# A change to a kernel

A Trainium2 kernel in Tile for eight cores. Each change is traced through the code before it is run; then its result is given, and at the end why.

## The inputs

From the reference program:

~~~python
D_MODEL = 1024
BATCH = 1
SEQ = 1024
DEPTH = 2
GRID_W = 64
CTX_LEN = 256
N_MIXERS = 4
MIX_CONV = 0
MIX_POOL = 1
MIX_MLA = 2
MIX_CHUNK = 3
BRANCH = D_MODEL
EPS = 1e-6
CONV_WIDTH = 31
POOL_WINDOWS = (2, 4, 8, 16)
POOL_GROUP = BRANCH // len(POOL_WINDOWS)
MLA_HEADS = D_MODEL // 128
MLA_NOPE = 128
MLA_ROPE = 64
MLA_V = 128
MLA_Q_RANK = 3 * D_MODEL // 8
MLA_KV_RANK = D_MODEL // 4
MLA_KVC = MLA_KV_RANK + MLA_ROPE
MLA_SCALE = (MLA_NOPE + MLA_ROPE) ** -0.5
ROPE_THETA = 10000.0
Q_BLOCK = 128
CHUNK = 128
CHUNK_GROUPS = 8
CHUNK_GC = BRANCH // CHUNK_GROUPS
kernel_name = 'hybrid_interleaved_diffusion_block'
_drawn_inputs = setup_float32
def setup_float32(seed: int = 0) -> dict:
    key = jax.random.key(0)
    ks = iter(jax.random.split(key, 40))
    def nrm(shape, s):
        return jax.random.normal(next(ks), shape, jnp.float32) * s
    nA, nB, nC, nD = (_n_layers_of(k) for k in range(N_MIXERS))
    D, E = D_MODEL, BRANCH
    HQK = MLA_HEADS * (MLA_NOPE + MLA_ROPE)
    HKV = MLA_HEADS * (MLA_NOPE + MLA_V)
    HV = MLA_HEADS * MLA_V
    return {
        'x': nrm((BATCH, SEQ, D), 1.0),
        'c': nrm((BATCH, D), 1.0),
        'ctx': nrm((BATCH, CTX_LEN, D), 1.0),
        'c_ctx': nrm((D,), 1.0),
        'norm_g': 1.0 + nrm((DEPTH, D), 0.05),
        'w_mod': nrm((DEPTH, D, 3 * D), 0.5 * D ** -0.5),
        'b_mod': nrm((DEPTH, 3 * D), 0.01),
        'cv_w_in': nrm((nA, D, 3 * E), D ** -0.5),
        'cv_dw': nrm((nA, CONV_WIDTH, E), CONV_WIDTH ** -0.5),
        'cv_db': nrm((nA, E), 0.01),
        'cv_ln_g': 1.0 + nrm((nA, E), 0.05),
        'cv_ln_b': nrm((nA, E), 0.01),
        'cv_w_out': nrm((nA, E, D), E ** -0.5),
        'pl_w_in': nrm((nB, D, 2 * E), D ** -0.5),
        'pl_w_grp': nrm((nB, len(POOL_WINDOWS), POOL_GROUP, POOL_GROUP), POOL_GROUP ** -0.5),
        'pl_scale': 1.0 + nrm((nB, E), 0.05),
        'pl_w_out': nrm((nB, E, D), E ** -0.5),
        'ml_w_in': nrm((nC, D, MLA_KVC + MLA_Q_RANK + HV), D ** -0.5),
        'ml_q_norm': 1.0 + nrm((nC, MLA_Q_RANK), 0.05),
        'ml_kv_norm': 1.0 + nrm((nC, MLA_KV_RANK), 0.05),
        'ml_w_uq': nrm((nC, MLA_Q_RANK, HQK), MLA_Q_RANK ** -0.5),
        'ml_w_ukv': nrm((nC, MLA_KV_RANK, HKV), MLA_KV_RANK ** -0.5),
        'ml_nope_norm': 1.0 + nrm((nC, 2, MLA_NOPE), 0.05),
        'ml_rope_norm': 1.0 + nrm((nC, 2, MLA_ROPE), 0.05),
        'ml_w_out': nrm((nC, HV, D), HV ** -0.5),
        'ch_w_in': nrm((nD, D, 3 * E), D ** -0.5),
        'ch_ln_g': 1.0 + nrm((nD, E), 0.05),
        'ch_ln_b': nrm((nD, E), 0.01),
        'ch_w_s': nrm((nD, CHUNK_GROUPS, CHUNK, CHUNK), CHUNK ** -0.5),
        'ch_b_s': 1.0 + nrm((nD, CHUNK, CHUNK_GROUPS), 0.05),
        'ch_w_out': nrm((nD, E, D), E ** -0.5),
    }
def setup_float32(seed=0):
    import zlib
    import numpy as np
    out = dict(_drawn_inputs(seed))
    spreads = {}
    factors = {'norm_g': 3.738,
     'b_mod': 6.801,
     'cv_db': 8.0,
     'cv_ln_g': 8.0,
     'cv_ln_b': 33.185,
     'pl_scale': 6.262}
    for name, (base, spread) in spreads.items():
        noise = np.random.default_rng([zlib.crc32(name.encode()), seed]).standard_normal(out[name].shape)
        drawn = base * np.exp(spread * noise) if base else spread * noise
        out[name] = jnp.asarray(drawn.astype(out[name].dtype))
    for name, factor in factors.items():
        out[name] = (out[name] * factor).astype(out[name].dtype)
    return out
def setup_inputs():
    return {k: jnp.asarray(v).astype(jnp.bfloat16) for k, v in setup_float32(0).items()}
~~~

## The kernel

This version passes the check below.

~~~python
import numpy as np
import ml_dtypes
import concourse.bass as bass
from concourse import mybir
from concourse.libnrt import PhysicalAddress, get_dma_mask_from_physical, logical_to_physical_core_id
BF = mybir.dt.bfloat16
F32 = mybir.dt.float32
ACT = mybir.ActivationFunctionType
ALU = mybir.AluOpType
AX = ("core_a", "core_b", "hbm")
EPS = 1e-6
P = 128
H = 144
def input_shard_spec():
    return {
        "x": (None, AX, None),
        "w_mod": (None, None, AX),
        "b_mod": (None, AX),
        "cv_dw": (None, None, AX),
        "cv_db": (None, AX),
    }
def _consts():
    bf = ml_dtypes.bfloat16
    cm = np.zeros((P, 256), np.float32)
    cm[:, :P] = np.eye(P)
    cm[np.arange(P), P + np.arange(P) % 32] = 1
    L = 1024
    tab = np.zeros((8, P, 544), np.float32)
    for core in range(8):
        t = core * P + np.arange(P)
        for g in range(4):
            h = 1 << g
            tab[core, :, g * P:(g + 1) * P] = 1.0 / (np.minimum(t + h, L) - np.maximum(t - h, 0))
        for w in range(2):
            i = core * P - 8 + 16 * w + np.arange(P)
            tab[core, :, 512 + w] = (i >= 0) & (i < L)
        for i in range(8):
            if core > 0:
                tab[core, (core - 1) * 16 + 8 + i, 514 + i] = 1
            if core < 7:
                tab[core, (core + 1) * 16 + i, 522 + i] = 1
    return cm.astype(bf), tab.reshape(8 * P, 544).astype(bf)
def kernel(tc, ins, outs):
    nc = tc.nc
    out = outs[0]
    cm_np, tab_np = _consts()
    cm_d = nc.inline_tensor(cm_np, name="cmask")
    tab_d = nc.inline_tensor(tab_np, name="ctab")
    G8 = [list(range(8))]
    V, S, T, PL = nc.vector, nc.scalar, nc.tensor, nc.gpsimd
    dma = nc.sync.dma_start
    dma2 = nc.scalar.dma_start
    pools = [tc.tile_pool(name="sb", bufs=1), tc.tile_pool(name="ps", bufs=8, space=bass.MemoryType.PSUM)]
    sb, pp = [p.__enter__() for p in pools]
    def st(shape, dt=BF, name=None, tag=None):
        return sb.tile(shape, dt, name=name, tag=tag or name)
    def ps(dt=F32, name="psb"):
        return pp.tile([P, 512 if dt == F32 else 1024], dt, name=name, tag="ps")
    def after(a, b, sync=False):
        cls = mybir.DependencyClass.Sync if sync else mybir.DependencyClass.NoSync
        tc.add_manual_dep(a.ins, b.ins.name, mybir.DependencyInfo(cls, mybir.DependencyReason.DATA), reason="order")
        return a
    vra = st([30, P], BF, "vra")
    cm = st([P, 256], BF, "cm")
    xo = st([P, 1024], BF, "xo")
    wm = [st([P, 8, 384], BF, f"wm{i}") for i in range(2)]
    wmr = [ins["w_mod"][i].rearrange("(k p) n -> p k n", p=P) for i in range(2)]
    dma(out=xo[:], in_=ins["x"][0])
    dma(out=cm[:], in_=cm_d[:, :])
    dma(out=wm[0][:], in_=wmr[0])
    ident = cm[:, 0:P]
    mask = cm[:, P:P + 32]
    ones = st([P, P], BF, "ones")
    V.memset(ones[:], 1.0)
    onesf = st([P, P], F32, "onesf")
    PL.memset(onesf[:], 1.0)
    nhalf = st([P, 2], F32, "nhalf")
    V.memset(nhalf[:], -0.5)
    warm = st([P, 1], BF, "warm")
    S.activation(warm[:], ones[:, 0:1], ACT.Silu)
    dma2(out=vra[0:8, :], in_=ins["c"][0].rearrange("(k p) -> k p", p=P))
    dma2(out=vra[8:24, :], in_=ins["norm_g"][:, :].rearrange("a (k p) -> (a k) p", p=P))
    dma2(out=vra[24:30, :], in_=ins["b_mod"][:, :].rearrange("a (m p) -> (a m) p", p=P))
    xe = st([16, 1024], BF, "xe")
    pid = nc.sync.partition_id()
    w0 = st([P, 8, 3, P], BF, "w0")
    wi = ins["cv_w_in"][0].rearrange("(k p) n -> p k n", p=P)
    def load_w0(j):
        return dma(out=w0[:, :, j, :], in_=wi[:, :, bass.ds(pid * P + j * 1024, P)])
    load_w0(1)
    dma(out=xe[0:8, :], in_=ins["x"][0, 0:8, :])
    dma(out=xe[8:16, :], in_=ins["x"][0, 120:128, :])
    vrb = st([32, P], BF, "vrb")
    PL.memset(vrb[:], 0.0)
    dwr = st([31, P], BF, "dwr")
    dma(out=dwr[:], in_=ins["cv_dw"][0])
    dma(out=vrb[0:8, :], in_=ins["cv_ln_g"][0].rearrange("(k p) -> k p", p=P))
    dma(out=vrb[8:16, :], in_=ins["cv_ln_b"][0].rearrange("(k p) -> k p", p=P))
    dma(out=vrb[24:25, :], in_=ins["cv_db"][:, :])
    marks = st([P, 16], BF, "marks")
    nmark = [0]
    def mark():
        n = nmark[0]
        nmark[0] += 1
        return after(PL.memset(marks[0:1, n:n + 1], 0.0), cc.last_trigger)
    xg = [st([P, 8, 2, P], BF, f"xg{i}") for i in range(4)]
    modg = [st([P, 8, 3], F32, f"modg{i}") for i in range(2)]
    edg = st([P, 1024], BF, "edg")
    sgr = st([P, 8, H], BF, "sgr")
    yrx = st([P, 8, H + 4], BF, "yrx")
    V.memset(yrx[:], 1.0)
    yr = yrx[:, :, 2:H + 2]
    shared = xg + modg + [edg, sgr, yrx]
    ctx = tc.collective(replica_groups=G8, shared_outs=[t[:] for t in shared], sems=len(shared) + 4)
    cc = ctx.__enter__()
    sem = {id(t): s for t, s in zip(shared, cc.sems)}
    fsem = cc.sems[len(shared):]
    def gather(dst, src, pat):
        inc = cc.remote_dma_broadcast_einops(dst[:], src, remote_sem=sem[id(dst)], repeat=pat)
        cc.wait_inc(sem[id(dst)], inc, acquire=[dst[:]])
        return mark()
    def a2a(dst, src_tile):
        src = src_tile[:]
        src = bass.AP(src.tensor, src.offset, [list(src.ap[0]), [P, 8], [1, H]])
        view = dst[:, :, 2:H + 2] if dst is yrx else dst[:]
        inc = cc.remote_dma_broadcast_einops(view, src, remote_sem=sem[id(dst)],
                                             rearrange="R p S f -> S p R f")
        cc.wait_inc(sem[id(dst)], inc, acquire=[dst[:]])
        return mark()
    def spin(n, src, dep=None, w=512):
        pj = ps(F32, "pj")
        for _ in range(n):
            r = T.matmul(pj[:, 0:w], ident, src, start=True, stop=True)
            if dep is not None:
                after(r, dep)
        return r
    ss2 = st([P, 2], F32, "ss2")
    ssx = st([P, 1], F32, "ssx")
    junk = st([P, 512], BF, "junk")
    junk2 = st([P, 512], BF, "junk2")
    S.activation(junk[:], xo[:, 0:512], ACT.Square, accum_out=ss2[:, 0:1])
    V.scalar_tensor_tensor(junk2[:], xo[:, 512:1024], 1.0, xo[:, 512:1024], ALU.mult, ALU.mult, accum_out=ss2[:, 1:2])
    V.tensor_tensor(ssx[:], ss2[:, 0:1], ss2[:, 1:2], ALU.add)
    rx = st([P, 1], F32, "rx")
    V.tensor_scalar(rx[:], ssx[:], 1.0 / 1024, EPS, ALU.mult, ALU.add)
    PL.tensor_tensor(rx[:], rx[:], nhalf[:, 0:1], ALU.pow)
    xh = st([P, 1024], BF, "xh")
    xs = st([P, 8, P], BF, "xs")
    def send_x(i):
        c = slice(256 * i, 256 * i + 256)
        V.tensor_scalar(xh[:, c], xo[:, c], rx[:], None, ALU.mult)
        tp = ps(BF, "tp")
        for j in range(2):
            T.transpose(tp[:, j * P:(j + 1) * P], xh[:, (2 * i + j) * P:(2 * i + j + 1) * P], ident)
        (S.copy if i == 1 else V.tensor_copy)(xs[:, 2 * i:2 * i + 2, :].rearrange("p k f -> p (k f)"), tp[:, 0:256])
        return gather(xg[i], xs[:, 2 * i:2 * i + 2, :], "R p k f -> S p R k f")
    cp0 = send_x(0)
    tv = ps(BF, "tv")
    T.transpose(tv[:, 0:30], vra[:, :], ident[0:30, 0:30])
    vec = st([P, 30], F32, "vec")
    V.tensor_copy(vec[:], tv[:, 0:30])
    sc_ = st([P, 8], BF, "silc")
    S.activation(sc_[:], vec[:, 0:8], ACT.Silu)
    mods = [st([P, 3], F32, f"mods{i}") for i in range(2)]
    def mod(i, dep=None):
        pm = ps(F32, "pm")
        for m in range(3):
            for k in range(8):
                r = T.matmul(pm[:, m:m + 1], wm[i][:, k, m * P:(m + 1) * P], sc_[:, k:k + 1], start=k == 0, stop=k == 7)
                if dep is not None:
                    after(r, dep)
        V.tensor_tensor(mods[i][:], pm[:, 0:3], vec[:, 24 + 3 * i:27 + 3 * i], ALU.add)
        gather(modg[i], mods[i][:], "R p m -> S p R m")
    def mod_vec(i, dep=None):
        A = st([P, 8], F32, f"A{i}")
        mg = modg[i][:].rearrange("p r m -> p (r m)")
        a = V.scalar_tensor_tensor(A[:], mg[:, 8:16], 1.0, vec[:, 8 + 8 * i:16 + 8 * i], ALU.add, ALU.mult)
        if dep is not None:
            after(a, dep)
        return A, mg[:, 0:8], mg[:, 16:24]
    mod(0)
    A0, sh0, gt0 = mod_vec(0)
    after(load_w0(0), cp0, True)
    send_x(1)
    send_x(2)
    cp3 = send_x(3)
    after(load_w0(2), cp3, True)
    xT = st([P, 8, H], BF, "xT")
    tp = ps(BF, "tp")
    for k in range(8):
        T.transpose(tp[:, k * P:(k + 1) * P], xo[:, k * P:(k + 1) * P], ident)
    S.copy(xT[:, :, 8:136], tp[:, :].rearrange("p (k f) -> p k f", k=8))
    after(dma(out=wm[1][:], in_=wmr[1]), cp3, True)
    tab = st([P, 544], BF, "tab")
    after(dma(out=tab[:], in_=tab_d[bass.ds(pid * P, P), :]), cp3, True)
    val, sel = tab[:, 512:514], tab[:, 514:530]
    wo0 = st([P, 8, 1024], BF, "wo0")
    wo1 = st([P, 8, 1024], BF, "wo1")
    wpl = st([P, 8, 2048], BF, "wpl")
    wgrp = st([P, 4, 2, 256], BF, "wgrp")
    plsb = st([P, 1024], BF, "plsb")
    wo0r = ins["cv_w_out"][0].rearrange("(k p) n -> p k n", p=P)
    wo1r = ins["pl_w_out"][0].rearrange("(k p) n -> p k n", p=P)
    wplr = ins["pl_w_in"][0].rearrange("(k p) n -> p k n", p=P)
    for hh in range(2):
        s4 = slice(4 * hh, 4 * hh + 4)
        after(dma(out=wo0[:, s4, :], in_=wo0r[:, s4, :]), cp3, True)
    after(dma(out=wgrp[:], in_=ins["pl_w_grp"][0].rearrange("g (c p) n -> p g c n", p=P)), cp3, True)
    after(dma(out=plsb[:], in_=ins["pl_scale"][:, :].broadcast_to([P, 1024])), cp3, True)
    sh0b = st([P, 8], BF, "sh0b")
    V.tensor_copy(sh0b[:], sh0)
    w0s = st([P, 3, 8, P], BF, "w0s")
    def scale_w0(j):
        for k in range(8):
            w = V.tensor_scalar(w0s[:, j, k, :], w0[:, k, j, :], A0[:, k:k + 1], None, ALU.mult)
            if j == 2:
                after(w, bacp)
    bias0 = st([P, 3], F32, "bias0")
    scale_w0(1)
    scale_w0(0)
    onw = st([P, 512], BF, "onw")
    PL.memset(onw[:], 1.0)
    pin = [[ps(F32, "pin") for _ in range(2)] for _ in range(2)]
    def inproj(acc, j, h, i, last=True):
        r = None
        for kk in range(2):
            k = 2 * i + kk
            r = T.matmul(acc[:, :], w0s[:, j, k, :], xg[i][:, 4 * h:4 * h + 4, kk, :], start=k == 0, stop=last and k == 7)
        return r
    def inproj_h(h, i):
        inproj(pin[h][1], 1, h, i)
        r = inproj(pin[h][0], 0, h, i, False)
        if i == 3:
            r = T.matmul(pin[h][0][:, :], dba[:], onw[:], start=False, stop=True)
        return r
    pb0 = ps(F32, "pb0")
    def bias_mm(n, j, dep):
        for k in range(8):
            m = T.matmul(pb0[:, n:n + 1], w0[:, k, j, :], sh0b[:, k:k + 1], start=k == 0, stop=k == 7, skip_group_check=True)
            after(m, dep)
        return m
    for h in range(2):
        pinb = inproj(pin[h][1], 1, h, 0)
    tvb = ps(BF, "tvb")
    after(T.transpose(tvb[:, 0:32], vrb[:, :], ident[0:32, 0:32]), pinb)
    pdw = ps(F32, "pdw")
    for p in range(4):
        for j in range(4):
            m = T.matmul(pdw[32 * p:32 * p + 32, 8 * j:8 * j + 8], dwr[:, 32 * j:32 * j + 32], ident[0:31, p:32:4],
                     start=True, stop=True, tile_position=(0, 32 * p), skip_group_check=True)
            after(m, pinb)
    bias_mm(0, 1, pinb)
    spin(1, xo[:, 0:512], m)
    for h in range(2):
        pin0 = inproj(pin[h][0], 0, h, 0)
    bias_mm(2, 0, pin0)
    for i in (1, 2):
        for h in range(2):
            inproj_h(h, i)
    V.tensor_scalar(bias0[:, 0:1], pb0[:, 0:1], 0.5, None, ALU.mult)
    V.tensor_copy(bias0[:, 2:3], pb0[:, 2:3])
    dba = st([P, P], BF, "dba")
    bacp = V.tensor_scalar(dba[:], ident, bias0[:, 2:3], None, ALU.mult)
    vecb = st([P, 32], F32, "vecb")
    V.tensor_copy(vecb[:], tvb[:, 0:32])
    lng, lnb, db = vecb[:, 0:8], vecb[:, 8:16], vecb[:, 24:25]
    dwt = st([P, 4, 8], BF, "dwt")
    S.copy(dwt[:].rearrange("p j q -> p (j q)"), pdw[:, 0:32])
    w4 = st([P, 4, 8, 32], BF, "w4")
    for j in range(4):
        V.tensor_tensor(w4[:, j], dwt[:, j, :].unsqueeze(2).broadcast_to([P, 8, 32]),
                         mask.unsqueeze(1).broadcast_to([P, 8, 32]), ALU.mult)
    for h in range(2):
        lastab = inproj_h(h, 3)
    scale_w0(2)
    bias_mm(1, 2, lastab)
    V.tensor_copy(bias0[:, 1:2], pb0[:, 1:2])
    YW = 1024 + 32
    y4 = st([P, 4, YW], BF, "y4")
    PL.memset(y4[:, :, 0:16], 0.0)
    PL.memset(y4[:, :, 1024:YW], 0.0)
    th = st([P, 1024], BF, "th")
    yg = st([P, 1024], BF, "yg")
    sgp = st([P, 1024 + 16], BF, "sgp")
    ycp = st([P, 1024 + 16], BF, "ycp")
    for t in (sgp, ycp):
        PL.memset(t[:, 0:8], 0.0)
        PL.memset(t[:, 1032:1040], 0.0)
    for h in range(2):
        sl = slice(512 * h, 512 * h + 512)
        S.activation(th[:, sl], pin[h][1][:, :], ACT.Tanh, scale=0.5, bias=bias0[:, 0:1])
        V.scalar_tensor_tensor(yg[:, sl], th[:, sl], 1.0, pin[h][0][:, :], ALU.add, ALU.mult)
    for h in range(2):
        sl = slice(512 * h, 512 * h + 512)
        n = 0
        for p in range(4):
            for j in range(4):
                eng = (V, V, PL, V, V, S, V, V, PL, V, S, V, (V, PL)[h], V, S, PL)[n]
                n += 1
                o, i_ = y4[32 * p:32 * p + 32, j, 15 - p + 512 * h:15 - p + 512 * h + 512], yg[32 * j:32 * j + 32, sl]
                cpy = (S.copy if eng is S else eng.tensor_copy)(o, i_)
                if eng is S:
                    lastcp = cpy
    pgc = {}
    def gmm(h, ks, dep):
        if h not in pgc:
            pgc[h] = ps(F32, "pgc")
        for k in ks:
            m = T.matmul(pgc[h][:, :], w0s[:, 2, k, :], xg[k // 2][:, 4 * h:4 * h + 4, k % 2, :], start=k == 0, stop=k == 7)
            after(m, dep)
        return m
    def gact(h):
        after(S.activation(sgp[:, 8 + 512 * h:520 + 512 * h], pgc[h][:, :], ACT.Silu, bias=bias0[:, 1:2]), lastcp)
    mod(1, lastab)
    gather(edg, xe[:], "R p f -> S (R p) f")
    gmm(0, range(4), lastab)
    for c0, cn in ((0, 480), (480, 272), (752, 272)):
        pc = ps(F32, "pc")
        for q in range(8):
            for j in range(4):
                lastc = T.matmul(pc[32 * j:32 * j + 32, 0:cn], w4[:, j, q, :], y4[:, j, c0 + 4 * q:c0 + 4 * q + cn],
                                 start=q == 0, stop=q == 7, tile_position=(0, 32 * j))
        if c0 == 480:
            yev = V.tensor_scalar(ycp[:, 8 + c0:8 + c0 + cn], pc[:, 0:cn], 0.5, db, ALU.mult, ALU.add)
        else:
            S.activation(ycp[:, 8 + c0:8 + c0 + cn], pc[:, 0:cn], ACT.Identity, scale=0.5, bias=db)
    evm = a2a(yrx, ycp)
    gmm(0, range(4, 8), lastc)
    gact(0)
    gmm(1, range(4), lastc)
    for g in range(4):
        wg = V.tensor_tensor(wgrp[:, g], wgrp[:, g], plsb[:, 256 * g:256 * g + 256].unsqueeze(1).broadcast_to([P, 2, 256]), ALU.mult)
        after(wg, yev)
    idA, idB = ident, cm[:, 112:128]
    def gram(pq, src, k):
        a, b = src[:, k, 0:P], src[:, k, 16:H]
        T.matmul(pq[:, 0:P], a, a, start=k == 0, stop=k == 7, skip_group_check=True)
        return T.matmul(pq[:, P:H], b, src[:, k, P:H], start=False, stop=k == 7, skip_group_check=True)
    def diag_of(pq, dst):
        V.scalar_tensor_tensor(junk[:, 0:P], pq[:, 0:P], 1.0 / 1024, idA, ALU.mult, ALU.mult, accum_out=dst[:, 0:1])
        V.scalar_tensor_tensor(junk[:, P:H], pq[:, P:H], 1.0 / 1024, idB, ALU.mult, ALU.mult, accum_out=dst[:, 1:2])
    def spread(col, dt, name, dep=None, vdep=None):
        d = st([P, H], dt, name)
        v = V.tensor_scalar(d[:, 0:P], idA, col[:, 0:1], None, ALU.mult)
        if vdep is not None:
            after(v, vdep)
        S.activation(d[:, P:H], idB, ACT.Copy, scale=col[:, 1:2])
        pb = ps(F32, "pb")
        r = T.matmul(pb[:, 0:H], (ones if dt == BF else onesf)[:], d[:], start=True, stop=True)
        if dep is not None:
            after(r, dep)
        return pb[:, 0:H], r
    pgr = ps(F32, "pgr")
    for r in range(8):
        T.matmul(pgr[:, 0:P + 1], yrx[:, r, 2:P + 2], yrx[:, r, 1:P + 2], start=r == 0, stop=r == 7, skip_group_check=True)
        lastgr = T.matmul(pgr[:, P + 1:H + 2], yrx[:, r, 18:H + 2], yrx[:, r, P + 2:H + 3], start=False, stop=r == 7,
                          skip_group_check=True)
    gmm(1, range(4, 8), lastgr)
    gact(1)
    evg = a2a(sgr, sgp)
    mu = st([P, 2], F32, "mu")
    m2 = st([P, 2], F32, "m2")
    rs = st([P, 2], F32, "rs")
    V.tensor_scalar(mu[:], pgr[:, 0:H + 2:H + 1], 1.0 / 1024, None, ALU.mult)
    V.scalar_tensor_tensor(m2[:], mu[:], 1.0, mu[:], ALU.mult, ALU.mult)
    diag_of(pgr[:, 1:H + 1], rs)
    V.tensor_scalar(m2[:], m2[:], EPS, None, ALU.subtract)
    for w in range(2):
        eps = V.tensor_scalar(rs[:, w:w + 1], rs[:, w:w + 1], m2[:, w:w + 1], EPS, ALU.subtract, ALU.max)
    PL.tensor_tensor(rs[:], rs[:], nhalf[:], ALU.pow)
    pmu, pbm = spread(mu, BF, "dmu", None, eps)
    mub = st([P, H], BF, "mub")
    S.copy(mub[:], pmu)
    spin(4, w0s[:, 0, 0:4, :], pbm)
    prs, pbr = spread(rs, BF, "drs")
    rsb = st([P, H], BF, "rsb")
    rsc = V.tensor_copy(rsb[:], prs)
    ph = ps(F32, "ph")
    for k in range(8):
        m = T.matmul(ph[:, 16 * k:16 * k + 16], edg[:, k * P:(k + 1) * P], sel, start=True, stop=True)
        after(m, pbr)
    spin(6, w0s[:, 0, 0:4, :], pbr)
    u = st([P, 8, H], BF, "u")
    z = st([P, 8, H], BF, "z")
    po = [ps(F32, "po") for _ in range(3)]
    def reg(banks, d, w):
        return banks[d // 3][:, (d % 3) * w:(d % 3 + 1) * w]
    for q in range(4):
        s2 = slice(2 * q, 2 * q + 2)
        after(V.tensor_tensor(u[:, s2], yr[:, s2], mub[:].unsqueeze(1).broadcast_to([P, 2, H]), ALU.subtract), eps)
    def z_mult(q):
        s2 = slice(2 * q, 2 * q + 2)
        V.tensor_tensor(u[:, s2], u[:, s2], rsb[:].unsqueeze(1).broadcast_to([P, 2, H]), ALU.mult)
        if q % 2:
            for k in (2 * q, 2 * q + 1):
                V.tensor_scalar(u[:, k, :], u[:, k, :], lng[:, k:k + 1], lnb[:, k:k + 1], ALU.mult, ALU.add)
            S.activation(z[:, s2], u[:, s2], ACT.Silu)
        else:
            for k in (2 * q, 2 * q + 1):
                S.activation(z[:, k, :], u[:, k, :], ACT.Silu, scale=lng[:, k:k + 1], bias=lnb[:, k:k + 1])
    def z_gate(q):
        s2 = slice(2 * q, 2 * q + 2)
        (PL if q == 1 else V).tensor_tensor(z[:, s2], z[:, s2], sgr[:, s2], ALU.mult)
        for k in (2 * q, 2 * q + 1):
            for d in range(8):
                T.matmul(reg(po, d, H), wo0[:, k, d * P:(d + 1) * P], z[:, k, :], start=k == 0 and d % 3 == 0, stop=k == 7,
                         skip_group_check=True)
    z_mult(0)
    z_mult(1)
    z_gate(0)
    z_mult(2)
    z_gate(1)
    z_mult(3)
    z_gate(2)
    z_gate(3)
    A1, sh1, gt1 = mod_vec(1, rsc)
    x1a = st([P, 8, H], BF, "x1a")
    x1n = st([P, 8, P + 4], BF, "x1n")
    V.tensor_copy(x1n[:, :, P:P + 1], sh1.unsqueeze(2))
    ph3 = ph[:, 0:P].rearrange("p (k f) -> p k f", k=8)
    V.tensor_copy(xT[:, :, 0:8], ph3[:, :, 0:8])
    V.tensor_copy(xT[:, :, 136:144], ph3[:, :, 8:16])
    for hh, k0, k1, dep in ((0, 0, 2, evm), (0, 2, 4, evm), (0, 4, 8, evg), (1, 0, 4, evg), (1, 4, 8, evg)):
        after(dma(out=wpl[:, k0:k1, 1024 * hh:1024 * hh + 1024], in_=wplr[:, k0:k1, 1024 * hh:1024 * hh + 1024]), dep, True)
    for hh in range(2):
        s4 = slice(4 * hh, 4 * hh + 4)
        after(dma(out=wo1[:, s4, :], in_=wo1r[:, s4, :]), evg, True)
    x1t = st([P, 8, H], BF, "x1t")
    GW = P + 1
    pv = {g: ps(F32, "pv") for g in (1, 3, 2, 0)}
    pr = ps(F32, "pr")
    def v_mm(g, ks):
        for k in ks:
            for n in range(2):
                c = 2 * g + n
                m = T.matmul(pv[g][:, n * H:(n + 1) * H], wpl[:, k, c * P:(c + 1) * P], x1a[:, k, :],
                             start=k == 0 and n == 0, stop=k == 7, skip_group_check=True)
        return m
    for d in range(8):
        V.scalar_tensor_tensor(x1t[:, d, :], reg(po, d, H), gt0[:, d:d + 1], xT[:, d, :], ALU.mult, ALU.add)
        S.activation(x1a[:, d, :], x1t[:, d, :], ACT.Copy, scale=A1[:, d:d + 1])
        gram(pr, x1t, d)
        if d >= 5:
            for g in (1, 3, 2, 0):
                v_mm(g, (d - 5,))
    for g in (1, 3, 2, 0):
        v_mm(g, (3,))
    r1 = st([P, 2], F32, "r1")
    diag_of(pr, r1)
    V.tensor_scalar(r1[:], r1[:], EPS, None, ALU.add)
    PL.tensor_tensor(r1[:], r1[:], nhalf[:], ALU.pow)
    V.tensor_tensor(r1[:], r1[:], val, ALU.mult)
    lastv = v_mm(1, range(4, 8))
    pr1, pbv = spread(r1, F32, "dr1", lastv)
    r1b = st([P, H], BF, "r1b")
    V.tensor_copy(r1b[:], pr1)
    for g in (3, 2, 0):
        v_mm(g, range(4, 8))
    bias1 = st([P, 8], F32, "bias1")
    sg1 = st([P, 8, P], BF, "sg1")
    vt = st([P, 8, H], BF, "vt")
    s_a = st([P, 8, H], BF, "s_a")
    s_b = st([P, 8, H], BF, "s_b")
    pd = st([P, 8, P], BF, "pd")
    def v_evict(g):
        t2 = slice(2 * g, 2 * g + 2)
        V.tensor_tensor(vt[:, t2], pv[g][:, 0:2 * H].rearrange("p (n f) -> p n f", n=2),
                        r1b[:].unsqueeze(1).broadcast_to([P, 2, H]), ALU.mult)
    def pooled(g):
        t2 = slice(2 * g, 2 * g + 2)
        E = PL if g == 1 else V
        cur, lo, hi, sh = vt, 0, H, 1
        nxt = s_a
        for lev in range(g + 1):
            a = 1 if lev == 0 else sh // 2
            b = 0 if lev == 0 else sh // 2
            lo2, hi2 = lo + a, hi - b
            E.tensor_tensor(nxt[:, t2, lo2:hi2], cur[:, t2, lo2 - a:hi2 - a], cur[:, t2, lo2 + b:hi2 + b], ALU.add)
            cur, nxt = nxt, (s_b if nxt is s_a else s_a)
            lo, hi, sh = lo2, hi2, sh * 2
        E.tensor_tensor(nxt[:, t2, 8:136], cur[:, t2, 8:136],
                        tab[:, g * P:(g + 1) * P].unsqueeze(1).broadcast_to([P, 2, P]), ALU.mult)
        E.tensor_tensor(pd[:, t2], nxt[:, t2, 8:136], vt[:, t2, 8:136], ALU.subtract)
    v_evict(1)
    pooled(1)
    for hh in range(4):
        s2 = slice(2 * hh, 2 * hh + 2)
        V.tensor_tensor(x1n[:, s2, 0:P], x1a[:, s2, 8:136], r1b[:, 8:136].unsqueeze(1).broadcast_to([P, 2, P]), ALU.mult)
    for g in (3, 2, 1, 0):
        pq = ps(F32, "pq")
        for n in range(2):
            c = 2 * g + n
            for k in range(8):
                T.matmul(pq[:, n * GW:(n + 1) * GW], wpl[:, k, 1024 + c * P:1024 + (c + 1) * P], x1n[:, k, 0:GW],
                         start=k == 0, stop=k == 7, skip_group_check=True)
        pq3 = pq[:, 0:2 * GW].rearrange("p (n f) -> p n f", n=2)
        S.copy(bias1[:, 2 * g:2 * g + 2].unsqueeze(2), pq3[:, :, P:P + 1])
        for n in range(2):
            c = 2 * g + n
            S.activation(sg1[:, c, :], pq3[:, n, 0:P], ACT.Silu, bias=bias1[:, c:c + 1])
    v_evict(3)
    v_evict(2)
    pooled(3)
    pooled(2)
    v_evict(0)
    pooled(0)
    y1 = st([P, 8, P], BF, "y1")
    for g in (3, 2, 1, 0):
        pw = ps(F32, "pw")
        for n in range(2):
            for c in range(2):
                T.matmul(pw[:, n * P:(n + 1) * P], wgrp[:, g, c, n * P:(n + 1) * P], pd[:, 2 * g + c, :],
                         start=c == 0, stop=c == 1, skip_group_check=True)
        t2 = slice(2 * g, 2 * g + 2)
        V.tensor_tensor(y1[:, t2], pw[:, 0:256].rearrange("p (n f) -> p n f", n=2), sg1[:, t2], ALU.mult)
    fs = st([P, 1024], BF, "fs")
    x2 = st([P, 8, P], BF, "x2")
    def finish_q(q, dep):
        pt = ps(BF, "pt")
        for n in range(2):
            d = 2 * q + n
            t = T.transpose(pt[:, n * P:(n + 1) * P], x2[:, d, :], ident)
            if dep is not None:
                after(t, dep)
        S.copy(fs[:, 256 * q:256 * q + 256], pt[:, 0:256])
    pf = [ps(F32, "pf") for _ in range(4)]
    def out_mm(q, ks):
        for n in range(2):
            d = 2 * q + n
            for k in ks:
                r = T.matmul(pf[q][:, n * P:(n + 1) * P], wo1[:, k, d * P:(d + 1) * P], y1[:, k, :],
                             start=n == 0 and k == 6, stop=k == 1, skip_group_check=True)
            if 1 in ks:
                V.scalar_tensor_tensor(x2[:, d, :], pf[q][:, n * P:(n + 1) * P], gt1[:, d:d + 1], x1t[:, d, 8:136], ALU.mult, ALU.add)
        return r
    KA, KB = (6, 7, 4, 5), (2, 3, 0, 1)
    out_mm(0, KA)
    for q in range(4):
        out_mm(q, KB)
        if q < 3:
            mid = out_mm(q + 1, KA)
            finish_q(q, mid)
    finish_q(3, None)
    for arm in tc.SwitchCoreId([mybir.EngineType.Pool]):
        me = arm.logical % 8
        base = arm.logical - me
        def phys(r):
            return logical_to_physical_core_id(base + r, arm.node_id_4, trn_type="TRN2")
        masks = [get_dma_mask_from_physical(phys(r), phys(0)) for r in range(8)]
        pa = PhysicalAddress.from_phys(phys(0), node_id=arm.node_id_4)
        for q in range(4):
            if me:
                cc.remote_dma(xg[q][:, me].rearrange("p k f -> p (k f)"), fs[:, 256 * q:256 * q + 256], remote_sem=fsem[q],
                              pid=pa.pnc, routing_id=pa.rid, dma_engine_mask=masks[me])
            else:
                cc.wait_inc(fsem[q], sum(bin(m).count("1") for m in masks[1:]), acquire=[xg[q][:]])
    for q in range(2):
        (dma2 if q else dma)(out=out[0, 0:P, 512 * q:512 * q + 512], in_=fs[:, 512 * q:512 * q + 512])
    orow = out[0].rearrange("(r p) n -> p r n", p=P)
    for q in range(4):
        c = slice(256 * q, 256 * q + 256)
        dma(out=orow[:, 1:8, c], in_=xg[q][:, 1:8].rearrange("p r k f -> p r (k f)"))
    ctx.__exit__(None, None, None)
    for p in reversed(pools):
        p.__exit__(None, None, None)
~~~

## The check

Each version is built for the chip and then run in the instruction-level simulator with its race detector on. The run must end, and the outputs must be finite and agree with the reference within bounds. A version can fail by a data race, a semaphore race, a deadlock, NaN or inf, wrong values, a read of memory that it has not written, or a refusal by the build. The simulator fills memory that was never written with NaN and refuses most reads of bytes that still belong to an earlier tile. Tile gives a tile its slot at its first write; tiles of one tag take their slots in the order in which the code first writes them, while other ready work may be reordered; a deadlock over slots is found when the kernel is built.

## Change 1, to the kernel above

~~~diff
--- before.py
+++ after.py
@@ -66,6 +66,7 @@
     wm = [st([P, 8, 384], BF, f"wm{i}") for i in range(2)]
     wmr = [ins["w_mod"][i].rearrange("(k p) n -> p k n", p=P) for i in range(2)]
     dma(out=xo[:], in_=ins["x"][0])
+    dma(out=vra[0:8, :], in_=ins["c"][0].rearrange("(k p) -> k p", p=P))
     dma(out=cm[:], in_=cm_d[:, :])
     dma(out=wm[0][:], in_=wmr[0])
     ident = cm[:, 0:P]
@@ -77,10 +78,9 @@
     nhalf = st([P, 2], F32, "nhalf")
     V.memset(nhalf[:], -0.5)
     warm = st([P, 1], BF, "warm")
-    S.activation(warm[:], ones[:, 0:1], ACT.Silu)
-    dma2(out=vra[0:8, :], in_=ins["c"][0].rearrange("(k p) -> k p", p=P))
-    dma2(out=vra[8:24, :], in_=ins["norm_g"][:, :].rearrange("a (k p) -> (a k) p", p=P))
-    dma2(out=vra[24:30, :], in_=ins["b_mod"][:, :].rearrange("a (m p) -> (a m) p", p=P))
+    wact = S.activation(warm[:], ones[:, 0:1], ACT.Silu)
+    after(dma2(out=vra[8:24, :], in_=ins["norm_g"][:, :].rearrange("a (k p) -> (a k) p", p=P)), wact)
+    after(dma2(out=vra[24:30, :], in_=ins["b_mod"][:, :].rearrange("a (m p) -> (a m) p", p=P)), wact)
     xe = st([16, 1024], BF, "xe")
     pid = nc.sync.partition_id()
     w0 = st([P, 8, 3, P], BF, "w0")
@@ -180,8 +180,8 @@
         return A, mg[:, 0:8], mg[:, 16:24]
     mod(0)
     A0, sh0, gt0 = mod_vec(0)
-    after(load_w0(0), cp0, True)
-    send_x(1)
+    cp1 = send_x(1)
+    after(load_w0(0), cp1, True)
     send_x(2)
     cp3 = send_x(3)
     after(load_w0(2), cp3, True)
@@ -193,7 +193,7 @@
     after(dma(out=wm[1][:], in_=wmr[1]), cp3, True)
     tab = st([P, 544], BF, "tab")
     after(dma(out=tab[:], in_=tab_d[bass.ds(pid * P, P), :]), cp3, True)
-    val, sel = tab[:, 512:514], tab[:, 514:530]
+    sel = tab[:, 514:530]
     wo0 = st([P, 8, 1024], BF, "wo0")
     wo1 = st([P, 8, 1024], BF, "wo1")
     wpl = st([P, 8, 2048], BF, "wpl")
@@ -239,8 +239,12 @@
             m = T.matmul(pb0[:, n:n + 1], w0[:, k, j, :], sh0b[:, k:k + 1], start=k == 0, stop=k == 7, skip_group_check=True)
             after(m, dep)
         return m
-    for h in range(2):
-        pinb = inproj(pin[h][1], 1, h, 0)
+    for i in range(2):
+        for h in range(2):
+            pinb = inproj(pin[h][1], 1, h, i)
+    for i in range(2):
+        for h in range(2):
+            pin0 = inproj(pin[h][0], 0, h, i, False)
     tvb = ps(BF, "tvb")
     after(T.transpose(tvb[:, 0:32], vrb[:, :], ident[0:32, 0:32]), pinb)
     pdw = ps(F32, "pdw")
@@ -250,13 +254,9 @@
                      start=True, stop=True, tile_position=(0, 32 * p), skip_group_check=True)
             after(m, pinb)
     bias_mm(0, 1, pinb)
-    spin(1, xo[:, 0:512], m)
+    bias_mm(2, 0, pin0)
     for h in range(2):
-        pin0 = inproj(pin[h][0], 0, h, 0)
-    bias_mm(2, 0, pin0)
-    for i in (1, 2):
-        for h in range(2):
-            inproj_h(h, i)
+        inproj_h(h, 2)
     V.tensor_scalar(bias0[:, 0:1], pb0[:, 0:1], 0.5, None, ALU.mult)
     V.tensor_copy(bias0[:, 2:3], pb0[:, 2:3])
     dba = st([P, P], BF, "dba")
@@ -288,19 +288,20 @@
         PL.memset(t[:, 1032:1040], 0.0)
     for h in range(2):
         sl = slice(512 * h, 512 * h + 512)
-        S.activation(th[:, sl], pin[h][1][:, :], ACT.Tanh, scale=0.5, bias=bias0[:, 0:1])
+        tha = S.activation(th[:, sl], pin[h][1][:, :], ACT.Tanh, scale=0.5, bias=bias0[:, 0:1])
         V.scalar_tensor_tensor(yg[:, sl], th[:, sl], 1.0, pin[h][0][:, :], ALU.add, ALU.mult)
     for h in range(2):
         sl = slice(512 * h, 512 * h + 512)
         n = 0
         for p in range(4):
             for j in range(4):
-                eng = (V, V, PL, V, V, S, V, V, PL, V, S, V, (V, PL)[h], V, S, PL)[n]
+                eng = (V, S, PL, V, S, V, V, PL, V, S, V, PL, V, S, V, (V, PL)[h])[n]
                 n += 1
                 o, i_ = y4[32 * p:32 * p + 32, j, 15 - p + 512 * h:15 - p + 512 * h + 512], yg[32 * j:32 * j + 32, sl]
                 cpy = (S.copy if eng is S else eng.tensor_copy)(o, i_)
                 if eng is S:
                     lastcp = cpy
+                    after(cpy, tha)
     pgc = {}
     def gmm(h, ks, dep):
         if h not in pgc:
@@ -336,9 +337,13 @@
         a, b = src[:, k, 0:P], src[:, k, 16:H]
         T.matmul(pq[:, 0:P], a, a, start=k == 0, stop=k == 7, skip_group_check=True)
         return T.matmul(pq[:, P:H], b, src[:, k, P:H], start=False, stop=k == 7, skip_group_check=True)
-    def diag_of(pq, dst):
-        V.scalar_tensor_tensor(junk[:, 0:P], pq[:, 0:P], 1.0 / 1024, idA, ALU.mult, ALU.mult, accum_out=dst[:, 0:1])
-        V.scalar_tensor_tensor(junk[:, P:H], pq[:, P:H], 1.0 / 1024, idB, ALU.mult, ALU.mult, accum_out=dst[:, 1:2])
+    ids = st([P, P], BF, "ids")
+    V.tensor_scalar(ids[:], ident, 1.0 / 1024, None, ALU.mult)
+    def diag_of(pq, dst, add):
+        V.scalar_tensor_tensor(junk[:, P:H], pq[:, P:H], 1024 * add, ids[:, 112:128], ALU.add, ALU.mult, accum_out=dst[:, 1:2])
+        V.scalar_tensor_tensor(junk[:, 0:P], pq[:, 0:P], 1024 * add, ids[:], ALU.add, ALU.mult, accum_out=dst[:, 0:1])
+    val = st([P, 2], F32, "val")
+    V.tensor_copy(val[:], tab[:, 512:514])
     def spread(col, dt, name, dep=None, vdep=None):
         d = st([P, H], dt, name)
         v = V.tensor_scalar(d[:, 0:P], idA, col[:, 0:1], None, ALU.mult)
@@ -363,14 +368,14 @@
     rs = st([P, 2], F32, "rs")
     V.tensor_scalar(mu[:], pgr[:, 0:H + 2:H + 1], 1.0 / 1024, None, ALU.mult)
     V.scalar_tensor_tensor(m2[:], mu[:], 1.0, mu[:], ALU.mult, ALU.mult)
-    diag_of(pgr[:, 1:H + 1], rs)
+    diag_of(pgr[:, 1:H + 1], rs, 0.0)
     V.tensor_scalar(m2[:], m2[:], EPS, None, ALU.subtract)
     for w in range(2):
         eps = V.tensor_scalar(rs[:, w:w + 1], rs[:, w:w + 1], m2[:, w:w + 1], EPS, ALU.subtract, ALU.max)
     PL.tensor_tensor(rs[:], rs[:], nhalf[:], ALU.pow)
     pmu, pbm = spread(mu, BF, "dmu", None, eps)
     mub = st([P, H], BF, "mub")
-    S.copy(mub[:], pmu)
+    V.tensor_copy(mub[:], pmu)
     spin(4, w0s[:, 0, 0:4, :], pbm)
     prs, pbr = spread(rs, BF, "drs")
     rsb = st([P, H], BF, "rsb")
@@ -379,7 +384,7 @@
     for k in range(8):
         m = T.matmul(ph[:, 16 * k:16 * k + 16], edg[:, k * P:(k + 1) * P], sel, start=True, stop=True)
         after(m, pbr)
-    spin(6, w0s[:, 0, 0:4, :], pbr)
+    spin(7, w0s[:, 0, 0:4, :], pbr)
     u = st([P, 8, H], BF, "u")
     z = st([P, 8, H], BF, "z")
     po = [ps(F32, "po") for _ in range(3)]
@@ -387,7 +392,7 @@
         return banks[d // 3][:, (d % 3) * w:(d % 3 + 1) * w]
     for q in range(4):
         s2 = slice(2 * q, 2 * q + 2)
-        after(V.tensor_tensor(u[:, s2], yr[:, s2], mub[:].unsqueeze(1).broadcast_to([P, 2, H]), ALU.subtract), eps)
+        after((PL if q > 1 else V).tensor_tensor(u[:, s2], yr[:, s2], mub[:].unsqueeze(1).broadcast_to([P, 2, H]), ALU.subtract), eps)
     def z_mult(q):
         s2 = slice(2 * q, 2 * q + 2)
         V.tensor_tensor(u[:, s2], u[:, s2], rsb[:].unsqueeze(1).broadcast_to([P, 2, H]), ALU.mult)
@@ -400,11 +405,12 @@
                 S.activation(z[:, k, :], u[:, k, :], ACT.Silu, scale=lng[:, k:k + 1], bias=lnb[:, k:k + 1])
     def z_gate(q):
         s2 = slice(2 * q, 2 * q + 2)
-        (PL if q == 1 else V).tensor_tensor(z[:, s2], z[:, s2], sgr[:, s2], ALU.mult)
+        zl = (PL if q == 1 else V).tensor_tensor(z[:, s2], z[:, s2], sgr[:, s2], ALU.mult)
         for k in (2 * q, 2 * q + 1):
             for d in range(8):
                 T.matmul(reg(po, d, H), wo0[:, k, d * P:(d + 1) * P], z[:, k, :], start=k == 0 and d % 3 == 0, stop=k == 7,
                          skip_group_check=True)
+        return zl
     z_mult(0)
     z_mult(1)
     z_gate(0)
@@ -412,14 +418,14 @@
     z_gate(1)
     z_mult(3)
     z_gate(2)
-    z_gate(3)
-    A1, sh1, gt1 = mod_vec(1, rsc)
+    zl = z_gate(3)
+    A1, sh1, gt1 = mod_vec(1, zl)
     x1a = st([P, 8, H], BF, "x1a")
     x1n = st([P, 8, P + 4], BF, "x1n")
-    V.tensor_copy(x1n[:, :, P:P + 1], sh1.unsqueeze(2))
+    after(V.tensor_copy(x1n[:, :, P:P + 1], sh1.unsqueeze(2)), zl)
     ph3 = ph[:, 0:P].rearrange("p (k f) -> p k f", k=8)
-    V.tensor_copy(xT[:, :, 0:8], ph3[:, :, 0:8])
-    V.tensor_copy(xT[:, :, 136:144], ph3[:, :, 8:16])
+    after(V.tensor_copy(xT[:, :, 0:8], ph3[:, :, 0:8]), zl)
+    after(V.tensor_copy(xT[:, :, 136:144], ph3[:, :, 8:16]), zl)
     for hh, k0, k1, dep in ((0, 0, 2, evm), (0, 2, 4, evm), (0, 4, 8, evg), (1, 0, 4, evg), (1, 4, 8, evg)):
         after(dma(out=wpl[:, k0:k1, 1024 * hh:1024 * hh + 1024], in_=wplr[:, k0:k1, 1024 * hh:1024 * hh + 1024]), dep, True)
     for hh in range(2):
@@ -446,15 +452,19 @@
     for g in (1, 3, 2, 0):
         v_mm(g, (3,))
     r1 = st([P, 2], F32, "r1")
-    diag_of(pr, r1)
-    V.tensor_scalar(r1[:], r1[:], EPS, None, ALU.add)
+    diag_of(pr, r1, EPS)
+    V.tensor_scalar(r1[:, 1:2], r1[:, 1:2], EPS, None, ALU.max)
     PL.tensor_tensor(r1[:], r1[:], nhalf[:], ALU.pow)
-    V.tensor_tensor(r1[:], r1[:], val, ALU.mult)
-    lastv = v_mm(1, range(4, 8))
-    pr1, pbv = spread(r1, F32, "dr1", lastv)
+    dr1 = st([P, H], F32, "dr1")
+    V.tensor_scalar(dr1[:, 0:P], idA, r1[:, 0:1], val[:, 0:1], ALU.mult, ALU.mult)
+    V.tensor_scalar(dr1[:, P:H], idB, r1[:, 1:2], val[:, 1:2], ALU.mult, ALU.mult)
+    v_mm(1, range(4, 8))
+    lastv = v_mm(3, range(4, 8))
+    pb1 = ps(F32, "pb1")
+    after(T.matmul(pb1[:, 0:H], onesf[:], dr1[:], start=True, stop=True), lastv)
     r1b = st([P, H], BF, "r1b")
-    V.tensor_copy(r1b[:], pr1)
-    for g in (3, 2, 0):
+    V.tensor_copy(r1b[:], pb1[:, 0:H])
+    for g in (2, 0):
         v_mm(g, range(4, 8))
     bias1 = st([P, 8], F32, "bias1")
     sg1 = st([P, 8, P], BF, "sg1")
@@ -494,9 +504,9 @@
                 T.matmul(pq[:, n * GW:(n + 1) * GW], wpl[:, k, 1024 + c * P:1024 + (c + 1) * P], x1n[:, k, 0:GW],
                          start=k == 0, stop=k == 7, skip_group_check=True)
         pq3 = pq[:, 0:2 * GW].rearrange("p (n f) -> p n f", n=2)
-        S.copy(bias1[:, 2 * g:2 * g + 2].unsqueeze(2), pq3[:, :, P:P + 1])
         for n in range(2):
             c = 2 * g + n
+            S.copy(bias1[:, c:c + 1], pq3[:, n, P:P + 1])
             S.activation(sg1[:, c, :], pq3[:, n, 0:P], ACT.Silu, bias=bias1[:, c:c + 1])
     v_evict(3)
     v_evict(2)
@@ -524,22 +534,28 @@
                 after(t, dep)
         S.copy(fs[:, 256 * q:256 * q + 256], pt[:, 0:256])
     pf = [ps(F32, "pf") for _ in range(4)]
+    prev = [None]
     def out_mm(q, ks):
         for n in range(2):
             d = 2 * q + n
             for k in ks:
                 r = T.matmul(pf[q][:, n * P:(n + 1) * P], wo1[:, k, d * P:(d + 1) * P], y1[:, k, :],
                              start=n == 0 and k == 6, stop=k == 1, skip_group_check=True)
+                if prev[0] is not None:
+                    after(r, prev[0])
+                prev[0] = r
             if 1 in ks:
                 V.scalar_tensor_tensor(x2[:, d, :], pf[q][:, n * P:(n + 1) * P], gt1[:, d:d + 1], x1t[:, d, 8:136], ALU.mult, ALU.add)
         return r
     KA, KB = (6, 7, 4, 5), (2, 3, 0, 1)
     out_mm(0, KA)
-    for q in range(4):
+    out_mm(1, KA)
+    out_mm(0, KB)
+    finish_q(0, out_mm(1, KB))
+    for q in (2, 3):
+        mid = out_mm(q, KA)
+        finish_q(q - 1, mid)
         out_mm(q, KB)
-        if q < 3:
-            mid = out_mm(q + 1, KA)
-            finish_q(q, mid)
     finish_q(3, None)
     for arm in tc.SwitchCoreId([mybir.EngineType.Pool]):
         me = arm.logical % 8
~~~

### Trace

1. The hunks in order:
- `vra[0:8]` load moves to the sync queue. `wact` names the warm activation, and both scalar-queue `vra` loads get a NoSync edge to it.
- `load_w0(0)` waits on `cp1` instead of `cp0`.
- `val` leaves the bf16 `tab` view and becomes an F32 [P,2] tile.
- In-projection is regrouped: j=1 for i=0,1, then j=0 for i=0,1, then `tvb`, `pdw`, both bias groups, then `inproj_h(h, 2)`. One `spin` is removed.
- The engine tuple of the `y4` copies changes, and scalar copies follow `tha`.
- `ids` (bf16 [P,P]) is added and `diag_of` takes `add`. The `mub` copy moves to V, `spin(7)` replaces 6, and `u` subtraction for q=2,3 moves to PL.
- `zl` orders A1, the `x1n` column and the halo copies.
- `r1` adds epsilon in `diag_of`, takes a max on column 1, builds `dr1` directly, and uses `pb1`.
- `bias1` copies become one column each.
- `out_mm` is chained and reordered.

2. Does every byte of `vra` still have a writer before the transpose? Rows 0:8 come from sync, 8:24 and 24:30 from scalar. The transpose reads `vra[:, :]` with 30 rows, all three loads precede it in code, and the rows are disjoint. The two scalar-queue loads get an edge to `wact`, which reads only `ones` and writes `warm` and so needs no `vra` load, so that edge cannot close a cycle.

3. Can `load_w0(0)` wait on itself through `cp1`? `cp1` is a Pool memset behind the trigger of `xg[1]`. Its source is `xs[:, 2:4]`, from `xo`, `rx` and `ident`; none reads `w0`. The next sync wait is `cp3`, later in the same Pool chain. `scale_w0(1)` reads the slice loaded without a wait, and `scale_w0(0)` stands after the load. No loop forms.

4. Accumulation in `pin`, by hand. For `pin[h][1]`: i=0 gives k=0 (start) and 1; i=1 gives 2,3; `inproj_h(h,2)` gives 4,5; `inproj_h(h,3)` gives 6,7 with stop at 7. For `pin[h][0]`: k=0 (start),1,2,3 with `last` False, then 4,5,6,7, then the `dba` matmul with stop. Each k appears once per bank. Only `inproj_h(h,3)` uses `dba`, and `dba` is assigned before that call. `pin0` is now the i=1, h=1 instruction, bound before `bias_mm(2, 0, pin0)`.

5. Are there enough PSUM slots at this point? First-write order is pin01, pin11, pin00, pin10, `tvb`, `pdw`, `pb0`: seven live of eight. The transposes before them were released by their copies. `pgc` takes an eighth; `pm` and `pc` follow, when `tvb` and `pdw` have been drained by `vecb` and `dwt`, which need no later matmul. The removed `pj` only lowers the demand.

6. The `pb0` groups share one bank and each begins with start. Does `bias_mm(2, 0, …)`, now directly behind `bias_mm(0, 1, …)`, damage column 0? In code order column 0 reaches k=7 before column 2 starts. The PSUM page of the Trainium skill says that start clears the bits and not the data, so a finished sum stays. Matmuls complete in issue order, and dependencies on the bank are kept by bank. The V reads follow.

7. Engine tuple: V,S,PL,V,S,V,V,PL,V,S,V,PL,V,S,V,(V,PL)[h] has 16 entries, n=0..15. First trip: p=0,j=0, `y4[0:32,0,15:527]` from `yg[0:32,0:512]`. Middle: n=7, p=1,j=3, PL writes 32:64, columns 14:526, from partitions 96:128. Last: h=1,p=3,j=3, columns 524:1036 below YW=1056. All operands are in SBUF. For h=0 a scalar copy follows `tha` of h=1, which needs `pin[1][1]` and `bias0`, both independent of `y4`. That order is achievable.

8. `ids` is ident × 2^-10, exact in bf16. With add=0 the value is unchanged. With add=EPS, column 0 sums (diag + 1024·EPS)/1024 = diag/1024 + EPS on all 128 partitions. In column 1, `ids[:, 112:128]` is nonzero only on partitions 112..127; the others sum to 0. Would pow(-0.5) give inf there? The line `V.tensor_scalar(r1[:, 1:2], r1[:, 1:2], EPS, None, ALU.max)` lifts 0 to 1e-6, so pow gives 1000, and idB zeroes it. For `rs`, the older max with EPS still covers both columns. No inf times zero arises.

9. `dr1` uses pointers `r1[:, 0:1]` and `val[:, 0:1]`. The VectorE page of the Trainium skill requires two [P,1] scalars to share a dtype; both are F32, because `val` is copied out of `tab` into an F32 tile. Both column ranges, 0:128 and 128:144, are written before the matmul with `onesf`. The old name "dr1" came from the `spread` call that is gone, so the tag is not shared. `tab` is loaded behind `cp3`, independent of the V copy that waits for it.

10. `pb1` slot: `po` three, `pr` one and `pv` four make eight, so `pb1` needs a release. The three `po` banks are read out by the `x1t` loop, which does not need `pb1`. `v_mm(3, range(4,8))` writes `pv[3]`, already allocated. Then g=2,0 complete k=4..7; g=1 and 3 already have theirs. `ph` must be free before that set of eight: its readers now follow `zl`, the V multiply of q=3. `zl` needs `u`, `rsb`, `sgr` and the silu, none of which lies behind `pr` or `pv`. No slot cycle.

11. PL subtraction for q=2,3: `yr`, `mub` and `u` are SBUF, legal for GpSimd. Its edge to `eps` is NoSync across engines and so orders nothing by itself at run time. Is anything left unprotected? `mub` is written by V and read by PL, a tracked dependency; `yr` was acquired through `wait_inc`. `z_mult(2)` reads `u` on V after PL, also tracked. `mub` comes from `pmu`, whose `d` half follows `eps`, so the edge is redundant. The V copy reads PSUM, which VectorE may.

12. `zl` from `z_gate(3)` is a V instruction, since only q=1 picks PL. A1, the `x1n` column, and `xT` 0:8 and 136:144 still precede their readers in code.

13. `bias1`: both sides are [P,1]; n=0 writes column 2g, n=1 column 2g+1, each read by the next activation and tracked.

14. Output: q0 KA, q1 KA, q0 KB, q1 KB, q2 KA, q2 KB, q3 KA, q3 KB. Each bank starts at n=0,k=6; n=1 overwrites on clear bits, and nothing else starts in that bank. Each half has all eight k and stops at k=1. The `prev` chain follows code order, so no cycle. `finish_q` runs for 0, 1, 2, 3 once each, after both `x2` halves are written. Slots: pw×4, pf0, pf1, pt, pf2, pt, pf3, pt, pt; each `pw` is freed by its `y1` multiply, before the `KB` matmuls need it.

15. Remote writes into core 0's `xg` at the end: core 0's last reads are `gmm(1, …)`, which feed `sgp` and the `sgr` exchange that every sender waits on before its `fs`. That chain is untouched. SBUF grows by about half a KiB.

16. Weighing: no fault was found. The riskiest new access is the column-1 pow on zero diagonals, closed by the max with EPS; next is the Pool read of `mub`, closed by the tracked write on V. What remains is doubt about how the builder treats the cross-engine NoSync edge. The forecast is a pass.

Verdict before the run: it passes the check (chance of passing: 88 in 100).

### Result

The version passed the check.

## Why change 1 passed

A near version produced NaN or inf:

~~~text
concourse.bass_interp.WorkerFailure: Worker process crashed during simulation: 1 (exit code 1), 2 (exit code 1), 3 (exit code 1), 4 (exit code 1), 5 (exit code 1), 6 (exit code 1), 7 (exit code 1), 8 (exit code 1)
Worker 1 raised bass_rust.NonfiniteError: r1_835 has 112 nonfinite elements, 87.5%
(The other workers' errors are in this exception's `raised`, and on stderr.)
~~~

From that version to this one:

~~~diff
--- before.py
+++ after.py
@@ -341,6 +341,6 @@
     V.tensor_scalar(ids[:], ident, 1.0 / 1024, None, ALU.mult)
     def diag_of(pq, dst, add):
+        V.scalar_tensor_tensor(junk[:, P:H], pq[:, P:H], 1024 * add, ids[:, 112:128], ALU.add, ALU.mult, accum_out=dst[:, 1:2])
         V.scalar_tensor_tensor(junk[:, 0:P], pq[:, 0:P], 1024 * add, ids[:], ALU.add, ALU.mult, accum_out=dst[:, 0:1])
-        V.scalar_tensor_tensor(junk[:, P:H], pq[:, P:H], 1024 * add, ids[:, 112:128], ALU.add, ALU.mult, accum_out=dst[:, 1:2])
     val = st([P, 2], F32, "val")
     V.tensor_copy(val[:], tab[:, 512:514])
@@ -454,4 +454,5 @@
     r1 = st([P, 2], F32, "r1")
     diag_of(pr, r1, EPS)
+    V.tensor_scalar(r1[:, 1:2], r1[:, 1:2], EPS, None, ALU.max)
     PL.tensor_tensor(r1[:], r1[:], nhalf[:], ALU.pow)
     dr1 = st([P, H], F32, "dr1")
~~~

The change could break most easily in column 1 of `r1`. `ids[:, 112:128]` is nonzero only on partitions 112 to 127, so on the other 112 partitions `(pq + 1024 * add) * ids` sums to 0, whatever `add` is. Pow with -0.5 turns 0 into inf.

The kernel before the change was protected by `V.tensor_scalar(r1[:], r1[:], EPS, None, ALU.add)`, which acted after the mask. Moving EPS inside `diag_of` puts it before the mask, and only the diagonal partitions get it. `V.tensor_scalar(r1[:, 1:2], r1[:, 1:2], EPS, None, ALU.max)` lifts the zeros to 1e-6, pow gives 1000, and the zeros of `idB` remove that value. Column 0 needs no such line, because every partition has its diagonal element there.

The near version lacks this line, and its message reports `r1_835 has 112 nonfinite elements, 87.5%`. That is 112 of 128, which fits a read of one column of `r1`; by the arithmetic above only column 1 has zeros, on exactly 112 partitions. The other differing lines only swap two sums that go to separate columns, so they do not explain the inf. The rule comes from the code's arithmetic and the message.

On a chip. No chip run of this version is shown, and a pass in the simulator leaves that open.

The trace in hindsight. Step 8 decided it: it found the zero sums on the partitions outside 112 to 127 and named the max line; the near run bears this out.

Step 15 is false in a side number: "SBUF grows by about half a KiB". The new tiles are `ids` (256 bytes per partition) and `val` (8 bytes), 264 bytes before padding; `dr1` existed already through `spread`. The conclusion about space is unaffected.

Step 5 is false in its order: "`pgc` takes an eighth; `pm` and `pc` follow". The call `mod(1, lastab)` stands before `gmm(0, range(4), lastab)`, so `pm` is the eighth tile first written and `pgc` the ninth. The conclusion holds, since `tvb` and `pdw` are released by `vecb` and `dwt`, which need neither tile.

The pass settles, for the simulator, the doubt in step 16 about the cross-engine NoSync edge, and shows that the build finds no deadlock over the slots counted in steps 5, 10 and 14. Step 16 left that edge to the builder's behaviour.

To carry over. When an epsilon moves from after a masked sum to inside it, check the rows where the mask is all zero, and find the line that keeps them above zero before a negative power.
